# A change to a kernel

A Trainium2 kernel in raw Bass. Each change is traced through the code before it is run; then its result is given, and at the end why.

## The inputs

From the reference program:

~~~python
D_MODEL = 1024
BATCH = 1
SEQ = 1024
DEPTH = 2
CTX_LEN = 256
GRID_W = 64
Q_BLOCK = 128
ROPE_BASE = 10000.0
EPS = 1e-6
GQA_HEADS = 8
GQA_KV_HEADS = 2
GQA_HEAD_DIM = 64
MLA_HEADS = 8
MLA_Q_RANK = 256
MLA_KV_RANK = 128
MLA_NOPE_DIM = 64
MLA_ROPE_DIM = 32
MLA_V_DIM = 64
ATTN_WIDTH = GQA_HEADS * GQA_HEAD_DIM + MLA_HEADS * MLA_V_DIM
ATTN_SPLITS = (GQA_HEADS * GQA_HEAD_DIM, GQA_KV_HEADS * GQA_HEAD_DIM, GQA_KV_HEADS * GQA_HEAD_DIM,
               MLA_Q_RANK, MLA_KV_RANK, MLA_ROPE_DIM, ATTN_WIDTH)
ATTN_IN = (GQA_HEADS + 2 * GQA_KV_HEADS) * GQA_HEAD_DIM + MLA_Q_RANK + MLA_KV_RANK + MLA_ROPE_DIM + ATTN_WIDTH
HY_WIDTH = D_MODEL
HY_ORDER = 2
HY_SHORT = 3
HY_BANDS = 16
HY_EMB = 1 + 2 * HY_BANDS
HY_FFN = 64
HY_FAST_DECAY = 0.3
HY_SLOW_DECAY = 1.5
HY_DECAY_TARGET = 1e-2
CONV_CH = D_MODEL // 2
CONV_WIDTH = 31
SB_HEADS = 8
SB_HEAD_DIM = 64
SB_WIDTH = SB_HEADS * SB_HEAD_DIM
EV_IN = 2 * CONV_CH + 3 * SB_WIDTH
EV_OUT_IN = CONV_CH + SB_WIDTH
def setup_inputs(seed=0):
    out = dict(first_inputs(seed))
    for name, value in second_inputs(seed + 1).items():
        if name != "x":
            out[name + "_2"] = value
    return out
def setup_inputs(seed=0):
    import zlib
    import numpy as np
    out = dict(_drawn_inputs(seed))
    spreads = {}
    factors = {'attn_q_norm': 5.718,
     'attn_k_norm': 7.489,
     'mla_q_norm': 6.615,
     'hy_conv_b': 17.534,
     'hy_freq': 4.135,
     'ev_dw_b_2': 3.386,
     'ev_ln_b_2': 4.556,
     'ev_q_g_2': 3.668,
     'ev_k_g_2': 5.114,
     'od_rg_b_2': 25.375,
     'od_ig_b_2': 8.0,
     'hy_ffn_b2': 3.209}
    for name, (base, spread) in spreads.items():
        noise = np.random.default_rng([zlib.crc32(name.encode()), seed]).standard_normal(out[name].shape)
        drawn = base * np.exp(spread * noise) if base else spread * noise
        out[name] = __import__('jax').numpy.asarray(drawn.astype(out[name].dtype))
    for name, factor in factors.items():
        out[name] = (out[name] * factor).astype(out[name].dtype)
    return out
~~~

## The kernel

This version passes the check below. Parts that the changes do not touch are left out, as marked.

~~~python
from contextlib import ExitStack
import math
import numpy as np
import concourse.bass as bass
from concourse import mybir
F32 = mybir.dt.float32
I32 = mybir.dt.int32
ALU = mybir.AluOpType
ACT = mybir.ActivationFunctionType
AX = mybir.AxisListType
P = 128
D = 1024
KT = D // P
L = 1024
TT = L // P
NC = 512
CTX = 256
EPS = 1e-6
GQ, GKV, HD = 8, 2, 64
MH, MQR, MKR = 8, 256, 128
NOPE, ROPE = 64, 32
QD = NOPE + ROPE
# ... lines 23 to 29 left out
KEYS = CTX + L
# ... lines 31 to 35 left out
def signals(n):
    return n + START
def tools(nc, ctx, tag):
    used, fresh = [], []
    def sb(name, shape, dt=F32):
        return ctx.enter_context(nc.sbuf_tensor(f"{tag}_{name}", shape, dt))
    def pb(name, shape, dt=F32):
        return ctx.enter_context(nc.psum_tensor(f"{tag}_{name}", shape, dt))
    def sem(name, software=False):
        if software:
            fresh.append(nc.alloc_semaphore(f"{tag}_{name}"))
            return fresh[-1]
        used.append(ctx.enter_context(nc.semaphore(f"{tag}_{name}")))
        return used[-1]
# ... lines 50 to 74 left out
    def __init__(self, eng, sem, start=0):
        self.eng, self.sem, self.start, self.n = eng, sem, start, 0
# ... lines 77 to 82 left out
        sb, pb, sem, begin = tools(nc, ctx, "const")
# ... lines 84 to 91 left out
def stage_modulations(nc, d, svec):
    S, Q = 2, MODS_AT_ONCE
    per = 3 * D // NC
    groups = 2 * per // Q
    with ExitStack() as ctx:
        sb, pb, sem, begin = tools(nc, ctx, "mod")
# ... lines 98 to 105 left out
        with nc.Block() as block:
            @block.sync
            def _(sp):
# ... lines 109 to 111 left out
                for g in range(groups):
# ... lines 113 to 116 left out
                    for j in range(Q):
                        layer, c = divmod(g * Q + j, per)
                        cols = slice(c * NC, (c + 1) * NC)
# ... lines 120 to 125 left out
            def _(act):
# ... lines 127 to 130 left out
                for g in range(groups):
                    s = g % S
                    act.wait_ge(summed, signals(g + 1))
                    for j in range(Q):
                        at = (g * Q + j) * NC
# ... lines 136 to 158 left out
    for kt in range(KT):
# ... lines 160 to 163 left out
def norm_transpose(nc, tag, ident, src, shift, scale, norm_w, hT):
    SL = 4
    with ExitStack() as ctx:
        sb, pb, sem, begin = tools(nc, ctx, tag)
# ... lines 168 to 170 left out
        cols = sb("cols", [P, 3, KT])
# ... lines 172 to 181 left out
        turned, out_act, out_dve = sem("turned"), sem("out_act"), sem("out_dve")
# ... lines 183 to 263 left out
def attention_project(nc, tag, d, ident, src, n_tiles, key0, vec, with_queries):
    S = 2
    HK, HMQ, HMK = GQ, GQ + GKV, GQ + GKV + MH
# ... lines 267 to 274 left out
    NCH, NU = len(chunks), len(ups)
# ... lines 276 to 278 left out
    h0 = 0 if with_queries else HK
    e0 = HMQ if with_queries else HMK
    q_stores, kv_stores = 3, 3
    with ExitStack() as ctx:
        sb, pb, sem, begin = tools(nc, ctx, tag)
# ... lines 284 to 288 left out
        cols, gain = sb("cols", [P, 3, KT]), sb("gain", [P, KT])
# ... lines 290 to 297 left out
        low, lowT = sb("low", [P, MQR + MKR]), sb("lowT", [P, 3, P])
# ... lines 299 to 303 left out
        turn = pb("turn", [P, 2, 4, P])
# ... lines 305 to 313 left out
        sqd, meand, rstd, normed, turned = (sem(n) for n in ("sqd", "meand", "rstd", "normed", "turned"))
# ... lines 315 to 326 left out
        def before(n, s):
            return (n, 0) if s else (n - 1, 1)
# ... lines 329 to 341 left out
        with nc.Block() as block:
            @block.sync
            def _(sp):
                def load_x(n, s):
                    sp.wait_ge(normed, signals(n * S + (s + 1)))
                    at = bass.ds(n * (S * P) + s * P, P) if not isinstance(n, int) else slice((n * S + s) * P, (n * S + s + 1) * P)
                    sp.dma_start(x[:, s, :], src[at, :]).then_inc(x_in[s], 16)
                def load_rope(n, s):
                    sp.wait_ge(heads_ready, signals(n * S + (s + 1)))
                    a = n * (S * P) + (s * P + key0)
                    at = bass.ds(a, P) if not isinstance(n, int) else slice(a, a + P)
                    sp.dma_start(rope_a[:, s, :, :], d["k_rope_a"][at, :, :]).then_inc(rope_in[s], 16)
                    sp.dma_start(rope_m[:, s, :, :], d["k_rope_m"][at, :, :]).then_inc(rope_in[s], 16)
                def store(n, s):
# ... lines 356 to 358 left out
                    keys = bass.ds(a + key0, P) if not isinstance(n, int) else slice(a + key0, a + key0 + P)
# ... lines 360 to 375 left out
                for dst, v, count in ((w_head[:, 0:GQ, :], "attn_q_norm", GQ), (w_head[:, GQ:, :], "attn_k_norm", GKV)):
                    sp.dma_start(dst, row(d[v][0], P).unsqueeze(1).to_broadcast([P, count, HD])).then_inc(cols_in, 16)
# ... lines 378 to 400 left out
            def _(pool):
                nc.gpsimd.memset(eps[:, :], EPS).then_inc(consts, 1)
                nc.gpsimd.memset(neg_half[:, :], -0.5).then_inc(consts, 1)
                nc.gpsimd.memset(inv_n[:, 0:GQ + GKV], 1.0 / HD).then_inc(consts, 1)
# ... lines 405 to 414 left out
                def back(n, s):
                    t = n * S + s
                    pool.wait_ge(head_ms, signals(t + 1))
                    nc.gpsimd.tensor_tensor(hms[:, :], hms[:, :], eps[:, :], ALU.add).then_inc(head_added, 1)
                    pool.wait_ge(head_added, signals(t + 1))
                    nc.gpsimd.tensor_tensor(hr[:, :], hms[:, :], neg_half[:, :], ALU.pow).then_inc(head_r, 1)
# ... lines 421 to 427 left out
            def _(act):
# ... lines 429 to 439 left out
                def project(n, s, c):
# ... lines 441 to 447 left out
                    part = acc[:, (s * NCH + c) % 2, 0:b - a]
                    if a < C_GATE:
                        nc.scalar.activation(proj[:, s, a:b], part, ACT.Copy).then_inc(copied, 1)
                    else:
                        nc.scalar.activation(gate[:, s, a - C_GATE:b - C_GATE], part, ACT.Silu).then_inc(copied, 1)
                def expand(n, s):
# ... lines 454 to 457 left out
                    for u, (kind, a, b) in enumerate(ups):
                        act.wait_ge(expanded, signals(t * NU + (u + 1)))
                        part = up[:, u % 2, 0:b - a]
                        if kind == "q":
                            nc.scalar.activation(flat[:, HMQ * QD + a:HMQ * QD + b], part, ACT.Copy,
                                                 scale=QD ** -0.5).then_inc(up_copied, 1)
                        else:
# ... lines 465 to 467 left out
                            nc.scalar.activation(values[:, s, GKV + h:GKV + h + m, :], both[:, :, NOPE:],
                                                 ACT.Copy).then_inc(up_copied, 1)
                def empty(n, s, g):
                    if g == 1 and with_queries:
                        act.wait_ge(q_out[s], signals(n * (16 * q_stores)))
                    act.wait_ge(h_turned, signals((n * S + s) * NG + (g + 1)))
                    m = len(groups[g - 1])
                    nc.scalar.activation(headsT[:, s, 4 * (g - 1):4 * (g - 1) + m, :], hturn[0:QD, 1, 0:m, :],
                                         ACT.Copy).then_inc(h_emptied[1], 1)
# ... lines 477 to 499 left out
            def _(dve):
                LINKS = 16
                dve.sem_inc(normed, S)
                dve.sem_inc(heads_ready, S)
# ... lines 504 to 521 left out
                def back(n, s):
# ... lines 523 to 537 left out
                    nc.vector.tensor_tensor(hms[:, h0:12], hss[:, h0:12], inv_n[:, h0:12], ALU.mult).then_inc(head_ms, 1)
# ... lines 539 to 575 left out
                def empty(n, s):
                    t = n * S + s
                    if with_queries:
                        dve.wait_ge(q_out[s], signals(n * (16 * q_stores)))
                    for g in range(2, NG, 2):
                        dve.wait_ge(h_turned, signals(t * NG + (g + 1)))
                        m = len(groups[g - 1])
                        nc.vector.tensor_copy(headsT[:, s, 4 * (g - 1):4 * (g - 1) + m, :],
                                              hturn[0:QD, 0, 0:m, :]).then_inc(h_emptied[0], 1)
# ... lines 585 to 587 left out
                def step(n, s, prev, next):
# ... lines 589 to 592 left out
                    if prev:
                        empty(*before(n, s))
                    if next:
                        modulate(*after(n, s))
                def finish(n, s):
                    back(n, s)
                    empty(n, s)
                schedule(dve, prepare, step, finish)
            @block.tensor
            def _(pe):
                def turn_tokens(n, s):
                    t = n * S + s
                    pe.wait_ge(normed, signals(t + (S + 1)))
                    for half, emptied in enumerate((hT_act, hT_dve)):
                        pe.wait_ge(emptied, signals(t))
                        for j in range(4):
                            kt = half * 4 + j
                            last = nc.tensor.transpose(turn[:, half, j, :], xn[:, kt * P:(kt + 1) * P], ident[:, :])
# ... lines 611 to 623 left out
                def turn_low(n, s):
# ... lines 625 to 627 left out
                    for j in range(3):
                        last = nc.tensor.transpose(hturn[:, 0, j, :], low[:, j * P:(j + 1) * P], ident[:, :])
                    last.then_inc(h_turned, 1)
                def expand(n, s):
# ... lines 632 to 634 left out
                    for u, (kind, a, b) in enumerate(ups):
# ... lines 636 to 643 left out
                def turn_heads(n, s, g):
# ... lines 645 to 648 left out
                    for j, h in enumerate(groups[g - 1]):
                        last = nc.tensor.transpose(hturn[0:QD, g % 2, j, :], heads[:, h, :], ident[:, :])
                    last.then_inc(h_turned, 1)
                def heads_part(n, s, c):
                    for part in after_chunk[c]:
                        if part == "low":
                            turn_low(n, s)
                        elif part == "expand":
                            expand(n, s)
                        else:
                            turn_heads(n, s, part)
                def step(n, s, prev, next):
                    for c in range(NCH):
                        project(n, s, c)
                        if prev and c in after_chunk:
                            heads_part(*before(n, s), c)
                        if next and c == NCH - 2:
                            turn_tokens(*after(n, s))
                def finish(n, s):
                    for c in after_chunk:
                        heads_part(n, s, c)
                pe.sem_inc(copied, 2)
                pe.sem_inc(up_copied, 2)
                schedule(pe, turn_tokens, step, finish)
def stage_attention_project(nc, d, ident):
    attention_project(nc, "ctx", d, ident, d["ctx"][0], CTX // P, 0, 1, False)
    attention_project(nc, "lat", d, ident, d["x"][0], L // P, CTX, 0, True)
def stage_attention(nc, d, ident):
    KTL = KEYS // P
# ... lines 678 to 705 stand in the diff
                with eng.Fori(0, seg[3]) as i:
                    body(i + n0, i, seg)
                n0 += seg[3]
        NPAIRS = sum(seg[3] for seg in SEGMENTS)
        begin()
        with nc.Block() as block:
            @block.sync
            def _(sp):
# ... lines 714 to 724 stand in the diff
            @block.gpsimd
            def _(pool):
                def body(n, i, seg):
                    for s in range(2):
                        pool.wait_ge(o_done, signals(n * PAIR + (s + 1) * TT))
                        cols = bass.ds(i * (2 * HD) + (seg[0] + s) * HD, HD)
                        pool.dma_start(d["o0"][:, cols].rearrange("(t p) e -> p t e", p=P), o[:, s, :, :])\
                            .then_inc(stored[s], 16)
                    for s in range(2):
                        pool.wait_ge(stored[s], n * 16 + 16)
                        pool.sem_inc(o_free[s], 1)
                pairs(pool, body)
            def bodies(eng, body):
                with eng.Fori(0, NPAIRS - 1) as n:
                    body(n, True)
                body(NPAIRS - 1, False)
            @block.scalar
# ... lines 742 to 763 stand in the diff
            def _(dve):
                def maximum(n, j):
                    dve.wait_ge(scored, signals(n * PAIR + (j + 1)))
                    nc.vector.tensor_reduce(nmax[:, j % 2:j % 2 + 1], scores[:, j % 2, 0:KEYS], AX.X, ALU.max,
# ... lines 768 to 843 stand in the diff
    front(0, 0)
    with eng.Fori(0, n_tiles // 2 - 1) as i:
        front(i, 1)
        back(i, 0)
        front(i + 1, 0)
        back(i, 1)
    front(n_tiles // 2 - 1, 1)
    back(n_tiles // 2 - 1, 0)
    back(n_tiles // 2 - 1, 1)
def project_out(nc, tag, ident, src, gate, w, gain, resid, dst, final_w=None):
    S = 2
    planes = len(src.shape) == 3
    with ExitStack() as ctx:
        sb, pb, sem, begin = tools(nc, ctx, tag)
        weights = sb("weights", [P, KT, D])
        a, g, x = sb("a", [P, S, D]), sb("g", [P, S, D]), sb("x", [P, S, D])
        aT = sb("aT", [P, S, KT, P])
        y = sb("y", [P, S, D])
        gain_row, final_row = sb("gain_row", [P, D]), sb("final_row", [P, D])
        junk, ss, r = sb("junk", [P, D]), sb("ss", [P, S]), sb("r", [P, S])
        eps, neg_half = sb("eps", [P, 1]), sb("neg_half", [P, 1])
        turn = pb("turn", [P, 2, 4, P])
        acc = pb("acc", [P, 2, NC])
        w_in = [sem(f"w_in{c}") for c in range(2)]
# ... lines 868 to 870 left out
        gated, turned, aT_act, aT_dve, product, scaled, summed, done, sqd, added, rstd = (
            sem(n) for n in ("gated", "turned", "aT_act", "aT_dve", "product", "scaled", "summed", "done", "sqd",
                             "added", "rstd"))
        a_loads = 2 if gate is not None else 1
        begin()
        with nc.Block() as block:
            @block.sync
            def _(sp):
                def load_a(n, s):
# ... lines 880 to 885 left out
                    if gate is not None:
# ... lines 887 to 890 left out
                def store(n, s):
                    if final_w is not None:
# ... lines 893 to 903 left out
                if final_w is not None:
                    sp.dma_start(final_row[:, :], row(final_w, P)).then_inc(rows_in, 16)
                with sp.Fori(0, TT // S - 1) as i:
# ... lines 907 to 915 left out
            def _(pool):
# ... lines 917 to 919 left out
                if final_w is not None:
                    with pool.Fori(0, TT // S) as i:
# ... lines 922 to 927 left out
            def _(act):
                def front(n, s):
# ... lines 930 to 932 left out
                    nc.scalar.activation(aT[:, s, 0:4, :], turn[:, 0, :, :], ACT.Copy).then_inc(aT_act, 1)
                def back(n, s):
                    t = n * S + s
                    if final_w is not None:
                        act.wait_ge(summed, signals(t + (S + 1)))
                        nc.scalar.activation(junk[:, :], y[:, s, :], ACT.Square, scale=D ** -0.5,
                                             accum_out=ss[:, s:s + 1]).then_inc(sqd, 1)
                two_halves(act, TT, front, back)
            @block.vector
            def _(dve):
                dve.sem_inc(summed, S)
                dve.sem_inc(scaled, 2)
# ... lines 945 to 948 left out
                def front(n, s):
# ... lines 950 to 952 left out
                    nc.vector.tensor_copy(aT[:, s, 4:KT, :], turn[:, 1, :, :]).then_inc(aT_dve, 1)
                def back(n, s):
                    t = n * S + s
                    dve.wait_ge(rows_in, signals(16 if final_w is None else 32))
                    dve.wait_ge(stored[s], signals(n * 16))
                    for c in range(2):
                        half = slice(c * NC, (c + 1) * NC)
                        dve.wait_ge(product, signals(t * 2 + (2 * S + c + 1)))
                        nc.vector.tensor_tensor(y[:, s, half], acc[:, c, :], gain_row[:, half], ALU.mult).then_inc(scaled, 1)
# ... lines 962 to 980 left out
            def _(pe):
                pe.sem_inc(product, 2 * S)
                pe.sem_inc(turned, 2 * S)
                def front(n, s):
# ... lines 985 to 990 left out
                    for half, emptied in enumerate((aT_act, aT_dve)):
                        pe.wait_ge(emptied, signals(t))
# ... lines 993 to 996 left out
                def back(n, s):
                    t = n * S + s
                    pe.wait_ge(aT_act, signals(t + 1))
                    pe.wait_ge(aT_dve, signals(t + 1))
                    for c in range(2):
                        pe.wait_ge(w_in[c], signals(16))
                        pe.wait_ge(scaled, signals(t * 2 + (c + 1)))
                        for kt in range(KT):
                            mm = nc.tensor.matmul(acc[:, c, :], aT[:, s, kt, :], weights[:, kt, c * NC:(c + 1) * NC],
                                                  start=(kt == 0), stop=(kt == KT - 1))
                        mm.then_inc(product, 1)
                two_halves(pe, TT, front, back)
HY_PARTS = 3
HY_FFN, HY_BANDS = 64, 16
HY_EMB = 1 + 2 * HY_BANDS
PH = 4
CCH = 256
PASSES = 2 * D // CCH
MT = L // PH // P
TILES = PH * MT
QP = D // CCH
TAPS = 3
def stage_hyena_project(nc, d, ident, hT, svec):
    CH_TILES = D // P
    with ExitStack() as ctx:
        sb, pb, sem, begin = tools(nc, ctx, "hyp")
# ... lines 1023 to 1027 left out
        Q, MOD_GROUPS = MODS_AT_ONCE, 2 * HY_PARTS
        m_weights, m_bias, m_rows = sb("m_weights", [P, KT, Q * NC]), sb("m_bias", [P, NC]), sb("m_rows", [P, NC])
        acc = pb("acc", [P, 2, L])
        turn = pb("turn", [P, 2, 4, P])
# ... lines 1032 to 1035 left out
        taps_in, product, centred, sides, conved, turned, uT_act, uT_dve = (
            sem(n) for n in ("taps_in", "product", "centred", "sides", "conved", "turned", "uT_act", "uT_dve"))
# ... lines 1038 to 1044 left out
        with nc.Block() as block:
            @block.sync
            def _(sp):
# ... lines 1048 to 1051 left out
                def load(i, s):
                    sp.wait_ge(product, signals(i * CH_TILES + (s + 1) * HALF_TILES))
                    sp.dma_start(weights[:, s, :, :], wv[:, :, bass.ds(i * D + s * NC, NC)]).then_inc(w_in[s], 16)
# ... lines 1055 to 1071 left out
            def _(pool):
                per = 6 * D // (Q * NC)
                for g in range(MOD_GROUPS):
                    layer, at = g // per, g % per * Q * NC
                    pool.wait_ge(m_product, signals(g))
                    wv2 = d["mod_w_2"][layer].rearrange("(p kt) n -> p kt n", kt=KT)
                    pool.dma_start(m_weights[:, :, :], wv2[:, :, at:at + Q * NC]).then_inc(m_in, 16)
                    if g:
# ... lines 1080 to 1084 left out
                        pool.sem_inc(m_free, 1)
                    for j in range(Q):
                        cols = slice(at + j * NC, at + (j + 1) * NC)
                        pool.dma_start(m_bias[32 * j:32 * (j + 1), :], row(d["mod_b_2"][layer, cols], 32)).then_inc(m_in, 16)
# ... lines 1089 to 1100 left out
            def _(act):
                def centre(i, m):
# ... lines 1103 to 1106 left out
                    nc.scalar.activation(u[:, s, :], acc[:, s, :], ACT.Identity, bias=bias[:, bass.ds(q, 1)],
                                         scale=taps[:, 1, bass.ds(q, 1)]).then_inc(centred, 1)
                def empty(i, m):
                    q = i * CH_TILES + m
                    s = m % 2
                    act.wait_ge(turned, signals(q * 2 + 1))
                    act.wait_ge(part_out[s], signals(i * (16 * HALF_TILES) + 16 * (m // 2)))
                    nc.scalar.activation(uT[:, s, 0:4, :], turn[:, 0, :, :], ACT.Copy).then_inc(uT_act, 1)
# ... lines 1115 to 1125 left out
            def _(dve):
# ... lines 1127 to 1135 left out
                def empty(i, m):
                    q = i * CH_TILES + m
                    s = m % 2
                    dve.wait_ge(turned, signals(q * 2 + 2))
                    dve.wait_ge(part_out[s], signals(i * (16 * HALF_TILES) + 16 * (m // 2)))
                    nc.vector.tensor_copy(uT[:, s, 4:TT, :], turn[:, 1, :, :]).then_inc(uT_dve, 1)
# ... lines 1142 to 1199 left out
def stage_filter_hidden(nc, d):
# ... lines 1201 to 1203 left out
    with ExitStack() as ctx:
        sb, pb, sem, begin = tools(nc, ctx, "hid")
        emb, hidden = sb("emb", [HY_EMB, L]), sb("hidden", [HY_FFN, 2, L])
        w1, w2 = sb("w1", [HY_EMB, HY_FFN]), sb("w2", [HY_FFN, HY_FFN])
        cols = sb("cols", [HY_FFN, 3])
        arg, turns = sb("arg", [HY_FFN, L]), sb("turns", [HY_FFN, L])
# ... lines 1210 to 1252 left out
def stage_long_conv(nc, d):
    with ExitStack() as ctx:
        sb, pb, sem, begin = tools(nc, ctx, "lc")
        fwd = sb("fwd", [P, MT, PH + 1, 2, MT * P])
        inv = sb("inv", [P, MT, PH, 2, MT * P])
# ... lines 1258 to 1264 left out
        first = sb("first", [1, CCH])
        total, rnorm = sb("total", [P, TILES, CCH]), sb("rnorm", [P, CCH])
        u, uskip, part = sb("u", [P, TILES, CCH]), sb("uskip", [P, TILES, CCH]), sb("part", [P, TILES, CCH])
# ... lines 1268 to 1305 left out
        def turn(engine, even_sum, odd_sum, even_diff, odd_diff, out, way):
# ... lines 1307 to 1314 left out
        with nc.Block() as block:
            @block.sync
            def _(sp):
# ... lines 1318 to 1334 left out
                def body(i, more, ahead):
                    if more:
                        load_u(i + 1)
                    sp.wait_ge(conv_done, signals(i * PH + PH))
                    sp.dma_start(tokens(i + QP), tiled(part)).then_inc(z_out, 16)
                    sp.wait_ge(z_out, signals(i * 16 + 16))
                    if more:
                        sp.dma_start(tiled(part), tokens(i + (QP + 1))).then_inc(part_in, 16)
                passes(sp, lambda: None, body)
            @block.tensor
            def _(pe):
# ... lines 1346 to 1371 left out
                def k_parts(b, cs):
                    def at(r, v):
# ... lines 1374 to 1394 left out
                def body(i, more, ahead):
# ... lines 1396 to 1416 left out
            def _(act):
# ... lines 1418 to 1446 left out
                def body(i, more, ahead):
# ... lines 1448 to 1464 left out
            def _(dve):
# ... lines 1466 to 1497 left out
                def body(i, more, ahead):
# ... lines 1499 to 1528 left out
            def _(pool):
# ... lines 1530 to 1561 left out
                def body(i, more, ahead):
# ... lines 1563 to 1584 left out
def stage_even_project(nc, d, ident, hT):
# ... lines 1586 to 1588 left out
    with ExitStack() as ctx:
        sb, pb, sem, begin = tools(nc, ctx, "evp")
# ... lines 1591 to 1604 left out
        turn = acc[:, 4:6, :].rearrange("p b (c n) -> p b c n", n=P)
# ... lines 1606 to 1825 left out
        sb, pb, sem, begin = tools(nc, ctx, "sba")
        qT, kT = sb("qT", [P, L]), sb("kT", [P, L])
        v = sb("v", [P, TT, SBW])
        stay, take = sb("stay", [P, 2, L]), sb("take", [P, 2, L])
# ... lines 1830 to 1832 left out
        causal, after = sb("causal", [P, P]), sb("after", [P, P])
        o = sb("o", [P, TT, P])
        scores = pb("scores", [P, 2, L])
        turn = pb("turn", [P, 2, 4, P])
        out = pb("out", [P, 2, NC])
        v_in, masks_in, consts = sem("v_in"), sem("masks_in"), sem("consts")
        head_in, stored = ([sem(f"{n}{h}") for h in range(2)] for n in ("head_in", "stored"))
        scored, sig_stay, sig_take, stay_masked, masked, scanned, weighed = (
            sem(n) for n in ("scored", "sig_stay", "sig_take", "stay_masked", "masked", "scanned", "weighed"))
        turned, weighted, o_done = sem("turned"), sem("weighted"), sem("o_done")
        emptied = [sem(f"emptied{b}") for b in range(2)]
# ... lines 1844 to 1895 left out
            def bodies(eng, body):
                with eng.Fori(0, PAIRS - 1) as n:
                    body(n, True)
                body(PAIRS - 1, False)
# ... lines 1900 to 1907 left out
                def empty(n, j):
                    for g, (k, m) in enumerate(groups(j)):
                        if place(j, g) % 2 == 1:
                            act.wait_ge(turned, signals(n * NG + (place(j, g) + 1)))
                            act.wait_ge(weighted, signals(earlier(n, j, 2)))
                            nc.scalar.activation(weightT[:, j % 2, k:k + m, :], turn[:, 1, 0:m, :], ACT.Copy)\
                                .then_inc(emptied[1], 1)
                def body(n, more):
                    for j in range(STEPS):
                        empty(n, j)
                        if j + 2 < STEPS or more:
                            sigmoids(n, j + 2)
# ... lines 1920 to 1924 left out
                def weigh(n, j):
                    s, e = j % 2, (j % TT + 1) * P
                    dve.wait_ge(masked, signals(n * STEPS + (j + 1)))
                    nc.vector.tensor_tensor_scan(left[:, s, L - e:L][:, ::-1], stay[:, s, L - e:][:, ::-1], zeros[:, 0:e],
                                                 1.0, ALU.mult, ALU.add).then_inc(scanned, 1)
                    dve.wait_ge(scanned, signals(n * STEPS + (j + 1)))
                    dve.wait_ge(turned, signals(n * NG + (place(j - 2, len(groups(j - 2)) - 1) + 1 if j >= 2 else 0)))
                    nc.vector.tensor_tensor(weight[:, s, L - e:], take[:, s, L - e:], left[:, s, L - e + 1:], ALU.mult)\
                        .then_inc(weighed, 1)
                def empty(n, j):
                    for g, (k, m) in enumerate(groups(j)):
                        if place(j, g) % 2 == 0:
                            dve.wait_ge(turned, signals(n * NG + (place(j, g) + 1)))
                            dve.wait_ge(weighted, signals(earlier(n, j, 2)))
                            nc.vector.tensor_copy(weightT[:, j % 2, k:k + m, :], turn[:, 0, 0:m, :]).then_inc(emptied[0], 1)
# ... lines 1940 to 1945 left out
                def body(n, more):
                    for j in range(STEPS):
                        empty(n, j)
                        if j + 1 < STEPS or more:
                            weigh(n, j + 1)
                        if j:
                            take_out(n, j - 1)
                    take_out(n, STEPS - 1)
# ... lines 1954 to 1988 left out
                def body(n, more):
                    for j in range(STEPS):
                        turn_weights(n, j)
                        if j + 2 < STEPS or more:
                            score(n, j + 2)
                        if j:
                            multiply(n, j - 1)
                    multiply(n, STEPS - 1)
# ... lines 1997 to 2001 left out
LRU_W = 4
LRU_C = 8.0
def stage_recurrence(nc, d, ident, hT, gain, resid, dst):
    SL = 4
# ... lines 2006 to 2008 left out
        sb, pb, sem, begin = tools(nc, ctx, "lru")
# ... lines 2010 to 2012 left out
        taps, cols = sb("taps", [P, LRU_W, KT]), sb("cols", [P, 4, KT])
# ... lines 2014 to 2020 left out
        px, py, pr, pi = (pb(n, [P, 2, NC]) for n in ("px", "py", "pr", "pi"))
# ... lines 2022 to 2102 left out
                def back(i, m):
                    q = i * SL + m
                    pe.wait_ge(conved, signals(q + 1))
                    pe.wait_ge(i_ready, signals(q))
                    for v, bank in enumerate((pr, pi)):
                        for c in range(2):
                            mm = nc.tensor.matmul(bank[:, c, :], gate_w[:, m, v, :], xc[:, m % 2, c * NC:(c + 1) * NC],
                                                  start=True, stop=True)
                    mm.then_inc(gates_made, 1)
# ... lines 2112 to 2218 left out
EXPERTS = GROUPS * PER_GROUP
# ... lines 2220 to 2225 left out
MAX_PER = L // MB
WSLOTS = 3
PARTS = 3
def moe_route(nc, d, tag, ident, layer, src, vecs, dest, gate, tokens, block_parts, block_slot, load_expert, load_after):
    S = 4
    with ExitStack() as ctx:
        sb, pb, sem, begin = tools(nc, ctx, tag)
# ... lines 2233 to 2238 left out
        iota, earlier = sb("iota", [P, P]), sb("earlier", [P, P])
        steps128, ones, token = sb("steps128", [P, MAX_PER]), sb("ones", [P, P]), sb("token", [P, TT])
        GE = [P, TT, GROUPS, PER_GROUP]
        scores, biased = sb("scores", GE), sb("biased", GE)
        hi, lo = sb("hi", [P, TT, GROUPS, 2]), sb("lo", [P, TT, GROUPS, 2])
        top, second, low2 = (sb(n, [P, TT, GROUPS]) for n in ("top", "second", "low2"))
        best, index = sb("best", [P, TT]), sb("index", [P, TT])
# ... lines 2246 to 2252 left out
        more = sb("more", [P, EXPERTS, MAX_PER])
# ... lines 2254 to 2264 left out
        turn = pb("turn", [P, 2, 4, P])
# ... lines 2266 to 2271 left out
        turned, hT_act, hT_dve, scored, sigmoid = (sem(n) for n in ("turned", "hT_act", "hT_dve", "scored", "sigmoid"))
# ... lines 2273 to 2332 left out
                def back(n, s):
                    t = n * S + s
                    act.wait_ge(turned, signals(t * 2 + (2 * S + 1)))
                    act.wait_ge(scored, signals(t + 1))
                    nc.scalar.activation(hT[:, s, 0:4, :], turn[:, 0, :, :], ACT.Copy).then_inc(hT_act, 1)
# ... lines 2338 to 2352 left out
                def back(n, s):
                    t = n * S + s
                    pe.wait_ge(hT_act, signals(t + 1))
                    pe.wait_ge(hT_dve, signals(t + 1))
                    for kt in range(KT):
                        mm = nc.tensor.matmul(logits[:, bass.ds(t, 1), :].rearrange("p a e -> p (a e)"), hT[:, s, kt, :],
                                              router[:, kt, :], start=(kt == 0), stop=(kt == KT - 1))
                    mm.then_inc(scored, 1)
# ... lines 2361 to 2386 left out
                def back(n, s):
                    t = n * S + s
                    dve.wait_ge(turned, signals(t * 2 + (2 * S + 2)))
                    dve.wait_ge(scored, signals(t + 1))
                    nc.vector.tensor_copy(hT[:, s, 4:KT, :], turn[:, 1, :, :]).then_inc(hT_dve, 1)
# ... lines 2392 to 2499 left out
    S = 2
    with ExitStack() as ctx:
        sb, pb, sem, begin = tools(nc, ctx, tag)
# ... lines 2503 to 2509 left out
        turn = pb("turn", [P, 2, 4, P])
# ... lines 2511 to 2516 left out
        parts_in, token_ready, asked, turned, xT_act, xT_dve = (
            sem(n) for n in ("parts_in", "token_ready", "asked", "turned", "xT_act", "xT_dve"))
# ... lines 2519 to 2529 left out
        def before(n, s):
            return (n, 0) if s else (n - 1, 1)
# ... lines 2532 to 2713 left out
    S = 4
    with ExitStack() as ctx:
        sb, pb, sem, begin = tools(nc, ctx, tag)
# ... lines 2717 to 2719 left out
        gain_in, weighted, steps, summed = sem("gain_in"), sem("weighted"), sem("steps"), sem("summed")
# ... lines 2721 to 2770 left out
    at = 6 * D * (layer + 1)
    sh2, sc2, g2 = (mods[at + n * D:at + (n + 1) * D] for n in (3, 4, 5))
    with ExitStack() as ctx:
        sb, _, _, _ = tools(nc, ctx, f"moe{layer}")
# ... lines 2775 to 2784 left out
    rows, cols = np.arange(L) // grid, np.arange(L) % grid
# ... lines 2786 to 2805 left out
    inv = waves.reshape(MT * P, PH, 2, MT, P).transpose(4, 3, 1, 2, 0) / L
# ... lines 2807 to 2833 left out
        ident = ctx.enter_context(nc.sbuf_tensor("ident", [P, P], F32))
# ... lines 2835 to 2869 left out
~~~

## The check

Each version is built for the chip and then run in the instruction-level simulator with its race detector on. The run must end, and the outputs must be finite and agree with the reference within bounds. A version can fail by a data race, a semaphore race, a deadlock, NaN or inf, wrong values, a read of memory that it has not written, or a refusal by the build. The simulator fills memory that was never written with NaN and refuses most reads of bytes that still belong to an earlier tile.

## Change 1, to the kernel above

~~~diff
--- before.py
+++ after.py
@@ -678,28 +678,37 @@
     KGROUPS = [(0, 4), (4, 4), (8, KTL - 8)]
     NGR = len(KGROUPS)
     PAIR = 2 * TT
+    COUPLES = PAIR // 2
+    HALF_K = KEYS // 2
+    SPARE = slice(KEYS, KEYS + 2 * P)
     SEGMENTS = [(0, 0, 0, 2), (4, 1, 0, 2), (GQ, GKV, 1, 4)]
+    SHARED = GQ // 2
+    LOADS = 5
     with ExitStack() as ctx:
         sb, pb, sem, begin = tools(nc, ctx, "att")
-        qT, kT = sb("qT", [QD, 2, L]), sb("kT", [QD, 2, KEYS])
+        qT, kT = sb("qT", [P, 2, L]), sb("kT", [P, 2, KEYS])
         v = sb("v", [P, 2, KTL, HD])
-        probs, probsT = sb("probs", [P, 2, KEYS]), sb("probsT", [P, 2, KTL, P])
-        nmax, total, inv = sb("nmax", [P, 2]), sb("total", [P, 2]), sb("inv", [P, 2])
+        probs, probsT = sb("probs", [P, 2, KEYS]), sb("probsT", [P, 2, KTL, 2 * P])
+        nmax, total, inv = sb("nmax", [P, 2]), sb("total", [P, 2]), sb("inv", [P, 4])
+        oT, stack = sb("oT", [P, 2, 2 * P]), sb("stack", [P, HD])
         o = sb("o", [P, 2, TT, HD])
         scores = pb("scores", [P, 2, 3 * NC])
         turn = pb("turn", [P, 2, 4, P])
-        out = [scores[:, (j + 1) % 2, KEYS:KEYS + HD] for j in range(PAIR - 1)] + [turn[:, 0, 0, 0:HD]]
         head_in = [sem(f"head_in{s}") for s in range(2)]
-        scored, maxed, expd, turned = sem("scored"), sem("maxed"), sem("expd"), sem("turned")
-        emptied = [sem(f"emptied{b}") for b in range(2)]
-        weighted, inverted, o_done = sem("weighted"), sem("inverted"), sem("o_done")
+        scored, maxed, expd, turned, stacked = sem("scored"), sem("maxed"), sem("expd"), sem("turned"), sem("stacked")
+        pT_act, pT_dve = sem("pT_act"), sem("pT_dve")
+        weighted, oT_out, backed, inverted, o_done = (sem(n) for n in ("weighted", "oT_out", "backed", "inverted", "o_done"))
         o_free = [sem(f"o_free{s}") for s in range(2)]
         stored = [sem(f"stored{s}", software=True) for s in range(2)]
-        def bank(j, g):
-            return (j * NGR + g) % 2
-        def before(j, g):
-            return sum(bank(a, c) == bank(j, g) for a in range(PAIR) for c in range(NGR) if (a, c) < (j, g))
-        PER_BANK = PAIR * NGR // 2
+        TURNS = []
+        for j in range(PAIR):
+            TURNS += [("probs", j, g) for g in range(NGR)]
+            if j % 2 and j >= 3:
+                TURNS.append(("back", (j - 3) // 2, 0))
+        TURNS.append(("back", COUPLES - 1, 0))
+        assert len(TURNS) % 2 == 0
+        def bank(what, j, g=0):
+            return TURNS.index((what, j, g)) % 2
         def pairs(eng, body):
             n0 = 0
             for seg in SEGMENTS:
@@ -714,11 +723,20 @@
                 def body(n, i, seg):
                     h0, k0, kstep, _ = seg
                     for s in range(2):
-                        sp.wait_ge(weighted, signals(n * PAIR + (s + 1) * TT))
+                        sp.wait_ge(weighted, signals(n * COUPLES + (s + 1) * (COUPLES // 2)))
                         kv = bass.ds(i * 2 + (k0 + s), 1) if kstep else slice(k0, k0 + 1)
-                        sp.dma_start(qT[:, s, :], d["QT"][bass.ds(i * 2 + (h0 + s), 1), :, :]
-                                     .rearrange("a e t -> (a e) t")).then_inc(head_in[s], 16)
-                        sp.dma_start(kT[:, s, :], d["KT"][kv, :, :].rearrange("a e t -> (a e) t")).then_inc(head_in[s], 16)
+                        head = bass.ds(i * 2 + (h0 + s), 1)
+                        if kstep:
+                            for e in (slice(0, HD), slice(HD, QD)):
+                                sp.dma_start(qT[e, s, :], d["QT"][head, e, :].rearrange("a e t -> (a e) t")).then_inc(head_in[s], 16)
+                                sp.dma_start(kT[e, s, :], d["KT"][kv, e, :].rearrange("a e t -> (a e) t")).then_inc(head_in[s], 16)
+                        else:
+                            for half in range(2):
+                                e, keys = slice(half * HD, (half + 1) * HD), slice(half * HALF_K, (half + 1) * HALF_K)
+                                sp.dma_start(qT[e, s, :], d["QT"][head, 0:HD, :].rearrange("a e t -> (a e) t"))\
+                                    .then_inc(head_in[s], 16)
+                                sp.dma_start(kT[e, s, 0:HALF_K], d["KT"][kv, 0:HD, keys].rearrange("a e t -> (a e) t"))\
+                                    .then_inc(head_in[s], 16)
                         sp.dma_start(v[:, s, :, :], d["V"][kv, :, :].rearrange("a (kt p) e -> p (a kt) e", p=P))\
                             .then_inc(head_in[s], 16)
                 pairs(sp, body)
@@ -742,22 +760,30 @@
             def _(act):
                 def exp(n, j):
                     act.wait_ge(maxed, signals(n * PAIR + (j + 1)))
+                    if not (isinstance(n, int) and n == 0 and j == 0):
+                        act.wait_ge(turned, signals(n * (PAIR * NGR) + NGR * (j - 1)))
                     nc.scalar.activation(probs[:, j % 2, :], scores[:, j % 2, 0:KEYS], ACT.Exp,
                                          bias=nmax[:, j % 2:j % 2 + 1], accum_out=total[:, j % 2:j % 2 + 1])\
                         .then_inc(expd, 1)
                 def body(n, more):
-                    def empty(j, gs):
-                        for g in gs:
+                    def empty(j):
+                        c, u = j // 2, j % 2
+                        act.wait_ge(weighted, signals(n * COUPLES + (COUPLES + max(c - 1, 0))))
+                        for g in range(2):
                             k, m = KGROUPS[g]
-                            if bank(j, g) == 1:
-                                act.wait_ge(turned, signals(n * (PAIR * NGR) + (j * NGR + g + 1)))
-                                nc.scalar.activation(probsT[:, j % 2, k:k + m, :], turn[:, 1, 0:m, :], ACT.Copy)\
-                                    .then_inc(emptied[1], 1)
+                            act.wait_ge(turned, signals(n * (PAIR * NGR) + (j * NGR + g + 1)))
+                            nc.scalar.activation(probsT[:, c % 2, k:k + m, u * P:(u + 1) * P], turn[:, bank("probs", j, g), 0:m, :],
+                                                 ACT.Copy).then_inc(pT_act, 1)
                     for j in range(PAIR):
-                        empty(j, range(NGR - 1))
-                        if j + 1 < PAIR or more:
-                            exp(n, j + 1)
-                        empty(j, [NGR - 1])
+                        following = j + 1 < PAIR or more
+                        if j % 2 == 0:
+                            if following:
+                                exp(n, j + 1)
+                            empty(j)
+                        else:
+                            empty(j)
+                            if following:
+                                exp(n, j + 1)
                 exp(0, 0)
                 bodies(act, body)
             @block.vector
@@ -768,76 +794,140 @@
                                             negate=True).then_inc(maxed, 1)
                 def body(n, more):
                     def empty(j):
-                        for g, (k, m) in enumerate(KGROUPS):
-                            if bank(j, g) == 0:
-                                dve.wait_ge(turned, signals(n * (PAIR * NGR) + (j * NGR + g + 1)))
-                                nc.vector.tensor_copy(probsT[:, j % 2, k:k + m, :], turn[:, 0, 0:m, :])\
-                                    .then_inc(emptied[0], 1)
+                        c, u = j // 2, j % 2
+                        k, m = KGROUPS[2]
+                        dve.wait_ge(turned, signals(n * (PAIR * NGR) + (j * NGR + NGR)))
+                        dve.wait_ge(weighted, signals(n * COUPLES + (COUPLES + max(c - 1, 0))))
+                        nc.vector.tensor_copy(probsT[:, c % 2, k:k + m, u * P:(u + 1) * P], turn[:, bank("probs", j, 2), 0:m, :])\
+                            .then_inc(pT_dve, 1)
                     def invert(j):
                         dve.wait_ge(expd, signals(n * PAIR + (j + 1)))
-                        dve.wait_ge(o_done, signals(n * PAIR + max(j - 1, 0)))
-                        nc.vector.reciprocal(inv[:, j % 2:j % 2 + 1], total[:, j % 2:j % 2 + 1]).then_inc(inverted, 1)
-                    def normalise(j):
-                        s, b = j // TT, j % 2
-                        dve.wait_ge(inverted, signals(n * PAIR + (j + 1)))
-                        dve.wait_ge(weighted, signals(n * PAIR + (PAIR + j + 1)))
-                        if j % TT == 0:
+                        dve.wait_ge(o_done, signals(n * PAIR + max(j - 3, 0)))
+                        nc.vector.reciprocal(inv[:, j % 4:j % 4 + 1], total[:, j % 2:j % 2 + 1]).then_inc(inverted, 1)
+                    def take(c):
+                        dve.wait_ge(weighted, signals(n * COUPLES + (COUPLES + c + 1)))
+                        dve.wait_ge(backed, signals(n * COUPLES + max(c - 1, 0)))
+                        nc.vector.tensor_copy(oT[:, c % 2, :], scores[:, 0, SPARE]).then_inc(oT_out, 1)
+                    def normalise(c):
+                        s = 2 * c // TT
+                        dve.wait_ge(inverted, signals(n * PAIR + (2 * c + 2)))
+                        dve.wait_ge(backed, signals(n * COUPLES + (c + 1)))
+                        if 2 * c % TT == 0:
                             dve.wait_ge(o_free[s], signals(n))
-                        nc.vector.tensor_scalar(o[:, s, j % TT, :], out[j], inv[:, b:b + 1], None, ALU.mult)\
-                            .then_inc(o_done, 1)
+                        for u in range(2):
+                            j = 2 * c + u
+                            nc.vector.tensor_scalar(o[:, s, j % TT, :], turn[:, bank("back", c), 0, u * HD:(u + 1) * HD],
+                                                    inv[:, j % 4:j % 4 + 1], None, ALU.mult).then_inc(o_done, 1)
                     for j in range(PAIR):
-                        empty(j)
                         invert(j)
-                        if j:
-                            normalise(j - 1)
+                        if j % 2 == 0 and j:
+                            take(j // 2 - 1)
                         if j + 2 < PAIR or more:
-                            maximum(n, j + 2)
-                    normalise(PAIR - 1)
+                            if j % 2 == 0:
+                                maximum(n, j + 2)
+                                empty(j)
+                            else:
+                                empty(j)
+                                maximum(n, j + 2)
+                        else:
+                            empty(j)
+                        if j % 2 and j >= 3:
+                            normalise((j - 3) // 2)
+                    take(COUPLES - 1)
+                    normalise(COUPLES - 1)
+                nc.vector.tensor_tensor(stack[:, :], ident[:, 0:HD], ident[:, HD:], ALU.add).then_inc(stacked, 1)
                 maximum(0, 0)
                 maximum(0, 1)
                 bodies(dve, body)
             @block.tensor
             def _(pe):
-                def score(n, j, chunk):
-                    s, t = j // TT % 2, j % TT
-                    if t == 0 and chunk == 0:
-                        pe.wait_ge(head_in[s], signals(n * 48 + 48 * (1 + j // PAIR)))
-                    if chunk == 0 and not (isinstance(n, int) and n == 0 and j < 2):
+                def score(n, j, shared):
+                    s, t, b = j // TT % 2, j % TT, j % 2
+                    cols = slice(t * P, (t + 1) * P)
+                    first = isinstance(n, int) and n == 0 and j < 2
+                    if t == 0:
+                        pe.wait_ge(head_in[s], signals(n * (16 * LOADS) + 16 * LOADS * (1 + j // PAIR)))
+                    if not first:
                         pe.wait_ge(expd, signals(n * PAIR + (j - 1)))
-                    a, b = chunk * NC, min(chunk * NC + NC, KEYS)
-                    mm = nc.tensor.matmul(scores[:, j % 2, a:b], qT[:, s, t * P:(t + 1) * P], kT[:, s, a:b],
-                                          start=True, stop=True)
-                    if b == KEYS:
-                        mm.then_inc(scored, 1)
-                def body(n, more):
-                    def weigh(j):
-                        for g in range(1, NGR):
-                            pe.wait_ge(emptied[bank(j, g)], signals(n * PER_BANK + (before(j, g) + 1)))
+                    low, high = slice(0, HD), slice(HD, 2 * HD)
+                    def part(e, a, z, offset):
+                        return nc.tensor.matmul(scores[:, b, a:z], qT[e, s, cols], kT[e, s, a - offset:z - offset],
+                                                start=True, stop=True)
+                    if shared:
+                        part(low, 0, NC, 0)
+                        part(high, HALF_K, 2 * NC, HALF_K)
+                    else:
+                        part(slice(0, QD), 0, NC, 0)
+                        part(slice(0, QD), NC, 2 * NC, 0)
+                    if not first and b == 0:
+                        pe.wait_ge(oT_out, signals(n * COUPLES + (j - 2) // 2))
+                    if shared:
+                        part(high, 2 * NC, KEYS, HALF_K)
+                        last = part(low, NC, HALF_K, 0)
+                    else:
+                        last = part(slice(0, QD), 2 * NC, KEYS, 0)
+                    last.then_inc(scored, 1)
+                def body(n, shared, following):
+                    def emptied(what, j, g=0):
+                        at = TURNS.index((what, j, g)) - 2
+                        back, turns = (0, at) if at >= 0 else (1, at + len(TURNS))
+                        what, j, g = TURNS[turns]
+                        if what == "back":
+                            pe.wait_ge(o_done, signals(n * PAIR + (2 * j + 2 - back * PAIR)))
+                        elif g < 2:
+                            pe.wait_ge(pT_act, signals(n * (2 * PAIR) + (2 * j + g + 1 - back * 2 * PAIR)))
+                        else:
+                            pe.wait_ge(pT_dve, signals(n * PAIR + (j + 1 - back * PAIR)))
+                    def turn_probs(j, g):
+                        emptied("probs", j, g)
+                        k, m = KGROUPS[g]
+                        for a in range(m):
+                            last = nc.tensor.transpose(turn[:, bank("probs", j, g), a, :], probs[:, j % 2, (k + a) * P:(k + a + 1) * P],
+                                                       ident[:, :])
+                        last.then_inc(turned, 1)
+                    def weigh(c):
+                        pe.wait_ge(pT_act, signals(n * (2 * PAIR) + (4 * c + 4)))
+                        pe.wait_ge(pT_dve, signals(n * PAIR + (2 * c + 2)))
+                        pe.wait_ge(oT_out, signals(n * COUPLES + c))
                         for kt in range(KTL):
-                            mm = nc.tensor.matmul(out[j], probsT[:, j % 2, kt, :], v[:, j // TT, kt, :],
-                                                  start=(kt == 0), stop=(kt == KTL - 1))
+                            e = slice(kt % 2 * HD, (kt % 2 + 1) * HD)
+                            mm = nc.tensor.matmul(scores[e, 0, SPARE], v[:, 2 * c // TT, kt, :], probsT[:, c % 2, kt, :],
+                                                  start=(kt < 2), stop=(kt >= KTL - 2))
                         mm.then_inc(weighted, 1)
+                    def back(c):
+                        pe.wait_ge(oT_out, signals(n * COUPLES + (c + 1)))
+                        emptied("back", c)
+                        for u in range(2):
+                            mm = nc.tensor.matmul(turn[:, bank("back", c), 0, u * HD:(u + 1) * HD], oT[:, c % 2, u * P:(u + 1) * P],
+                                                  stack[:, :], start=True, stop=True)
+                        mm.then_inc(backed, 1)
                     for j in range(PAIR):
                         pe.wait_ge(expd, signals(n * PAIR + (j + 1)))
-                        if j == 0:
-                            pe.wait_ge(o_done, signals(n * PAIR))
-                        for g, (k, m) in enumerate(KGROUPS):
-                            b = bank(j, g)
-                            pe.wait_ge(emptied[b], signals(n * PER_BANK + before(j, g)))
-                            for a in range(m):
-                                last = nc.tensor.transpose(turn[:, b, a, :], probs[:, j % 2, (k + a) * P:(k + a + 1) * P],
-                                                           ident[:, :])
-                            last.then_inc(turned, 1)
-                            if j + 2 < PAIR or more:
-                                score(n, j + 2, g)
-                        if j:
-                            weigh(j - 1)
-                    weigh(PAIR - 1)
-                pe.sem_inc(weighted, PAIR)
+                        turn_probs(j, 0)
+                        turn_probs(j, 1)
+                        if j % 2 == 0 and j:
+                            weigh(j // 2 - 1)
+                        if j + 2 < PAIR:
+                            score(n, j + 2, shared)
+                        elif following is not None:
+                            score(n, j + 2, following)
+                        turn_probs(j, 2)
+                        if j % 2 and j >= 3:
+                            back((j - 3) // 2)
+                    if following is not None:
+                        pe.wait_ge(expd, signals(n * PAIR + (PAIR + 1)))
+                    weigh(COUPLES - 1)
+                    back(COUPLES - 1)
+                pe.sem_inc(weighted, COUPLES)
+                pe.wait_ge(stacked, signals(1))
                 for j in range(2):
-                    for chunk in range(NGR):
-                        score(0, j, chunk)
-                bodies(pe, body)
+                    score(0, j, True)
+                with pe.Fori(0, SHARED - 1) as n:
+                    body(n, True, True)
+                body(SHARED - 1, True, False)
+                with pe.Fori(SHARED, NPAIRS - 1) as n:
+                    body(n, False, False)
+                body(NPAIRS - 1, False, None)
 def rows_of(n, s, slots=2):
     return bass.ds(n * (slots * P) + s * P, P)
 def two_halves(eng, n_tiles, front, back):
~~~

### Trace

1. Hunk by hunk.
- Setup: adds COUPLES=8, HALF_K=640, SPARE=1280:1536, SHARED=4, LOADS=5. It widens qT/kT to 128 partitions, probsT to 256 columns and inv to 4. It adds oT, stack and the semaphores pT_act, pT_dve, oT_out, backed, stacked, plus the TURNS list for the two `turn` banks.
- SP: five loads per head slot, waiting on `weighted` in couples.
- ACT: exp gains a `turned` wait; ACT empties groups 0 and 1.
- DVE: empties group 2, copies scores SPARE to oT (`take`), normalises couples from `turn`; builds `stack`.
- PE: split scores, transposed weighing into SPARE, `back` matmul, four-part loop.

2. Space. PSUM: scores is 2×1536 fp32 = 6 banks and turn is 2, making 8, unchanged. SBUF growth is probsT 10→20 KiB, oT 2 KiB and small tiles. The rest of the stage is about 40 KiB, so there is ample room.

3. Loads. For GQA pairs, `for half in range(2)` issues 2×(qT,kT), then v: 5×16=80. For MLA pairs, e is 0:64 and 64:96, again 4+1. PE waits `n * (16 * LOADS) + 16 * LOADS * (1 + j // PAIR)`: 80 for j=0, 160 for j=16 at n=0. The counts agree. Rows 96:128 are never read for MLA, since `slice(0, QD)` stops at 96.

4. Reuse of head slots. `signals(n * COUPLES + (s + 1) * (COUPLES // 2))` with `pe.sem_inc(weighted, COUPLES)`: for n=1, s=0 it needs 12, i.e. 8 plus weigh(0..3), the last readers of v slot 0. Scores for j≤7 were issued by step 5, before weigh(3) at step 8, and matmuls complete in program order according to the Trainium skill's TensorE page. For s=1 it needs 16, all eight weighs.

5. Shared score coverage. low 0:512 uses kT[0:64,0:512]; high 640:1024 uses kT[64:128,0:384]; high 1024:1280 uses 384:640; low 512:640 uses 512:640. Each column is written once, and no matmul crosses a bank. Could two row tiles meet in bank 1? `part(high, HALF_K, 2 * NC, HALF_K)` and `part(low, NC, HALF_K, 0)` are separated by the 256-column high matmul, which shares rows with the former. The fourth cannot start before the third, and the third needs those rows. Draining overlap is the only residue, and no accumulation depends on it.

6. Weigh. Even kt writes partitions 0:64, odd kt 64:128 of SPARE, each [64,256] with K=128. `start=(kt < 2)` opens one group per pair of quadrants. Does the second start clear the first's bits? The Trainium skill's PSUM page makes the zero region bank × written quadrants, so no. Score starts in the same bank are not interleaved: each loop of ten is contiguous on PE.

7. SPARE lies in bank 2 of slot 0, beside keys 1024:1280. At step j even, weigh follows `expd` j+1, so exp(j) has left slot 0. score(j+2) into bank 2 waits oT_out (j)/2, so take(j/2-1) has finished. At j=16 it needs 7: takes 0..6, the sixth from DVE step 14. For weigh(7), slot 0 holds score(16); `pe.wait_ge(expd, signals(n * PAIR + (PAIR + 1)))` orders it after exp(16), which itself follows maximum(16). score(n+1,2) waits oT_out 8(n+1), covering take(7). No bank conflict remains.

8. TURNS: 48 probs + 8 backs = 56, in PE issue order: p0..p2 triples, p3 triple, back0, …, p15 triple, back6, back7. Each bank alternates. Middle trip j=4: p4.0 (index 13) waits index 11, p3.2, pT_dve 4. p4.1 waits index 12, back0, o_done 2. p4.2 waits p4.0, pT_act 9. back6 (54) waits p15.1, pT_act 32; back7 (55) waits p15.2, pT_dve 16. Wrap: p0.0 waits back6 of the previous trip, p0.1 waits back7. All are the correct previous occupants.

9. First trip of that wrap: p0.0 at n=0 gives `n * PAIR + (2*6+2-16)` = -2, so the threshold is START-2, inside `pe.Fori(0, SHARED - 1)`. Is that negative, and does it matter? START's lines are left out. In signed arithmetic the wait passes at once, as it should. If START is at least 2 nothing is unusual. This cannot be closed from the printed lines and stays as a residual risk.

10. Probs reuse. exp(j) waits turned 3(j-1), i.e. transposes of j-2 complete; exp(n,16) needs 45, groups through j=14. The only case with a negative count, (0,0), is skipped. total[j%2] is rewritten by exp(j+2) after maxed j+3, which DVE issues after invert(j). nmax[j%2] is rewritten after invert(j) waited for exp(j).

11. probsT[c%2]: both emptiers wait `COUPLES + max(c - 1, 0)`, so weigh(c-2) is done; for c=0,1 the whole prior trip. Weigh waits pT_act 4c+4 and pT_dve 2c+2, i.e. two halves of 128 queries, all ten key tiles.

12. inv: four slots. invert(4) needs o_done 1, invert(5) needs 2; normalise(0) stood at DVE step 3. invert(0) of the next trip needs 16(n+1), after normalise(7). oT slot reuse waits backed c-1. `o` is guarded by o_free[s] at c=0 and c=4, and Pool's o_done counts 8 and 16 still hold.

13. Deadlock, middle trip j=4. ACT step 3: empty(3), exp(4). PE: turns p4.0 and p4.1 (needs normalise(0), DVE step 3, needing back0 from PE step 3 and take(0) from DVE step 2), weigh(1), score(6) up to bank 2. DVE: invert(4), take(1), which releases score(6); maximum(6); empty(4). ACT even step: exp(5) precedes empty(4), needing maximum(5) from DVE step 3 and score(5) from PE step 3. No cycle.

14. Deadlock, end of trip. PE step 15: score(17), p15.2, back6, then expd 17. ACT step 15 empties p15.0 and p15.1, then exp(16): maxed 17 came from DVE step 14, turned 45 from step 14. weigh(7) → take(7) → back7 → normalise(7) → next p0.1. ACT's next empty(0) waits for weigh(7), already fed by exp(16). SP's s=0 reload for n+1 was released by weigh(3), before score(16). No cycle. In the last trip `following is None` drops the expd wait and the extra scores, and DVE/ACT drop the matching maximum/exp.

15. back: out[q,e] = Σ oT[p,q]·stack[p,e]; stack = ident[:,0:64]+ident[:,64:], so partitions e and e+64 are summed, merging even and odd key tiles. u=0/1 occupy columns 0:64 and 64:128, which normalise reads. The second start clears bits, not data. PE waits `stacked`.

16. The segment switch: body(3, True, False) scores pair 4 with 96 rows, matching SP's kstep loads in the third segment. Operands start at partitions 0 or 64, legal on both sides; DVE reads one PSUM tensor per instruction.

17. Weighing. No ordering gap, wrong index or cycle was found. The riskiest access is weigh's write to SPARE beside live scores, closed by the expd 17 wait and `pe.wait_ge(oT_out, signals(n * COUPLES + (j - 2) // 2))`. The residual doubt is the START-2 threshold and the row-tile neighbours in bank 1. The forecast is a pass.

Verdict before the run: it passes the check (chance of passing: 77 in 100).

### Result

The version failed with a data race.

~~~text
PsumBankConflict: PSUM bank conflict (core 0): PE WRITE(att_scores) and the earlier PE WRITE(att_scores) both use PSUM bank 1, partitions 0-31, and nothing orders them: the earlier instruction is PE instruction #840 and engine PE is only synchronized with PE instructions through #838. PSUM collision: two Tensor Engine matmuls from different row tiles (stationary operands at SBUF partitions 64 and 0, tiling mode 64x128) write the same PSUM bank quadrant (partitions 0-127 and 0-127) without ordering. The PE array runs different row tiles of one tiling mode concurrently; on trn2 this is NRT error 1004 (PSUM_COLLISION) at 4 or more fp32 columns per matmul and silently wrong sums at 1-2 columns.
Prior Instruction I-3582 :  PE Matmult out=[dt.float32@att_scores_set+640:[[3072, 128], [1, 384]]] in=[dt.float32@att_kT_set+163840:[[2560, 64], [1, 384]], dt.float32@att_qT_set+131072:[[2048, 64], [1, 128]]] start_tensor_calc=True stop_tensor_calc=True tile_size=(64, 128) tile_position=(64, 0) 
Current Instruction I-3584 :  PE Matmult out=[dt.float32@att_scores_set+512:[[3072, 128], [1, 128]]] in=[dt.float32@att_kT_set+512:[[2560, 64], [1, 128]], dt.float32@att_qT_set:[[2048, 64], [1, 128]]] start_tensor_calc=True stop_tensor_calc=True tile_size=(64, 128) tile_position=(0, 0)  update:S[att_scored]++1
~~~

## Trying a fix

The message names two writes of `att_scores` in bank 1. The prior one starts at column 640, is 384 wide and has its stationary operand at partition 64: `part(high, HALF_K, 2 * NC, HALF_K)`. The current one starts at 512, is 128 wide and sits at partition 0: `part(low, NC, HALF_K, 0)`. The change cut the keys at `HALF_K` = 1280 // 2 = 640, inside the bank of columns 512 to 1023. Queue order, and the matmul between them, do not order two row tiles; PE is known synchronized only through #838, before #840. Step 5 noticed the pair but leaned on that middle matmul. Each bank and quadrant needs one row tile per tiling mode, or a completion wait or an explicit drain between the writes. Cutting at `NC`, in the loads and the scores alike, gives bank 0 to low and banks 1 and 2 to high, without another semaphore.

~~~diff
--- before.py
+++ after.py
@@ -680,5 +680,5 @@
     PAIR = 2 * TT
     COUPLES = PAIR // 2
-    HALF_K = KEYS // 2
+    LOW_K = NC
     SPARE = slice(KEYS, KEYS + 2 * P)
     SEGMENTS = [(0, 0, 0, 2), (4, 1, 0, 2), (GQ, GKV, 1, 4)]
@@ -733,8 +733,9 @@
                         else:
                             for half in range(2):
-                                e, keys = slice(half * HD, (half + 1) * HD), slice(half * HALF_K, (half + 1) * HALF_K)
+                                e = slice(half * HD, (half + 1) * HD)
+                                keys = slice(LOW_K, KEYS) if half else slice(0, LOW_K)
                                 sp.dma_start(qT[e, s, :], d["QT"][head, 0:HD, :].rearrange("a e t -> (a e) t"))\
                                     .then_inc(head_in[s], 16)
-                                sp.dma_start(kT[e, s, 0:HALF_K], d["KT"][kv, 0:HD, keys].rearrange("a e t -> (a e) t"))\
+                                sp.dma_start(kT[e, s, 0:keys.stop - keys.start], d["KT"][kv, 0:HD, keys].rearrange("a e t -> (a e) t"))\
                                     .then_inc(head_in[s], 16)
                         sp.dma_start(v[:, s, :, :], d["V"][kv, :, :].rearrange("a (kt p) e -> p (a kt) e", p=P))\
@@ -856,5 +857,5 @@
                     if shared:
                         part(low, 0, NC, 0)
-                        part(high, HALF_K, 2 * NC, HALF_K)
+                        part(high, LOW_K, 2 * NC, LOW_K)
                     else:
                         part(slice(0, QD), 0, NC, 0)
@@ -863,6 +864,5 @@
                         pe.wait_ge(oT_out, signals(n * COUPLES + (j - 2) // 2))
                     if shared:
-                        part(high, 2 * NC, KEYS, HALF_K)
-                        last = part(low, NC, HALF_K, 0)
+                        last = part(high, 2 * NC, KEYS, LOW_K)
                     else:
                         last = part(slice(0, QD), 2 * NC, KEYS, 0)
~~~

Keys 0:512 come from the low rows, 512:1280 from the high rows at offsets 0:768, so every score column is still written once and no bank of one slot holds scores from two row tiles. The loads stay at five, 80 counts, and 768 fits the 1280-column row of `kT`. Bank 2 keeps its `oT_out` wait. What remains is the threshold START-2 of step 9, and a later fault that this one hid, perhaps between weighing and scores in bank 2. Chance of passing: 80 in 100.

The patched version stopped with an error in the simulator.

~~~text
ValueError: sem-ge-reg wait on semaphore #194 (att_o_done) compares with register PE_tmp_3597 = -1, which the hardware reads as unsigned 4294967295. A wait value must be between 0 and 2147483647.
~~~

### A second try, on top of the first

The bank 1 message is gone and the run stops on another fault, which the first one may have hidden. PE waits on `att_o_done` for -1. In `emptied`, ("probs", 0, 0) has index 0, so `at` = -2 and the lookup lands on 56 - 2 = 54, ("back", 6, 0) of the trip before. The threshold is n * 16 + 2 * 6 + 2 - 16; at n = 0 that is -2, and -1 shows `signals` adding 1. This is the residual risk of step 9. The wait needs a value of at least `signals(0)` on every trip. Clamping the constant at 0 gives that and asks for both normalisations of couple 7 as well, which index 1 requires next anyway; no other wait counts or credits change. Index 1 gives exactly 0, and the printed waits outside `emptied` stay at or above 0.

~~~diff
--- before.py
+++ after.py
@@ -874,5 +874,5 @@
                         what, j, g = TURNS[turns]
                         if what == "back":
-                            pe.wait_ge(o_done, signals(n * PAIR + (2 * j + 2 - back * PAIR)))
+                            pe.wait_ge(o_done, signals(n * PAIR + max(2 * j + 2 - back * PAIR, 0)))
                         elif g < 2:
                             pe.wait_ge(pT_act, signals(n * (2 * PAIR) + (2 * j + g + 1 - back * 2 * PAIR)))
~~~

At n = 0 the threshold becomes `signals(0)`, as other first waits have. Later trips wait for 16 n, reached by `normalise(7)` of the trip before; that needs `back(7)`, which PE issued earlier, and nothing from the new trip, so no cycle arises. The stricter wait adds no race. The stop came before the rest of the stage ran, so a conflict around `SPARE` or at the segment switch may still appear. Chance of passing: 83 in 100.

The patched version passed the check.

The run confirms both repairs together; the patched version was not run on a chip. The cut at `NC` cures the row-tile fault without another wait, but gives up the even split: low rows take 512 keys, high rows 768. The clamp cures the negative threshold. On later trips `turn_probs(0, 0)` also waits for `normalise(7)` where `normalise(6)` would do; `turn_probs(0, 1)` needs `normalise(7)` anyway. The second try's "at least `signals(0)`" is stricter than the message, which asks only for a wait value of at least 0.

## Why change 1 failed

The rule that decides the first fault is on the Trainium skill's PSUM page: different row tiles must not access one bank at the same time, and software must order them. Before the change every score matmul read `qT[:, s, ...]` and `kT[:, s, a:b]` from partition 0, so a single row tile wrote each bank.

The second fault has its own rule: a wait value held in a register is compared unsigned, so a threshold below 0 becomes a huge count that the semaphore cannot reach, not a wait that passes at once. The first trip of a loop has to stay at 0 or above, for instance by credits or a clamp.

A chip may be exposed to the first fault as well: for two row tiles that do meet in one bank and quadrant, the skill page reports error 1004 at 4 or more columns. Whether this spaced pair overlaps on silicon was not run.

The trace in hindsight. Step 5 found the very pair and asked the right question, then closed it with "Draining overlap is the only residue, and no accumulation depends on it." Accumulation is beside the point: the row-tile collision concerns simultaneous writes to a bank and quadrant, whatever the columns. The 256-column high matmul at most delays the start of the low one; it does not make it wait until the earlier high writes have landed.

Step 7's "No bank conflict remains" holds for the spare columns of bank 2 and is too wide for the rest. Step 17 names "row-tile neighbours in bank 1" as a residual doubt, yet forecasts a pass, and its "No ordering gap, wrong index or cycle was found" repeats the error of step 5.

Step 9 computed the -2 correctly and named the right wait, but then offered signed arithmetic, in which "the wait passes at once", as a reading that would make it harmless. Both of its readings were left open because START was not printed; the second run settled it, with a threshold of -1 that the simulator refused. The patched version needed a repair for each of the two doubts that step 17 carried into its forecast.

To carry over. When a matmul is split over row tiles of the PE array, list for each PSUM bank and quadrant which row tile writes it. Two row tiles of one mode there need a completion wait or an explicit drain between them, even on disjoint columns and with another matmul in between. When a wait looks back into the previous trip of a loop, work out its threshold for trip 0: it must not be negative.
